# A change to a kernel

A Trainium2 kernel in raw Bass. Each change is traced through the code before it is run; then its result is given, and at the end why.

## The inputs

From the reference program:

~~~python
D_MODEL = 1024
BATCH = 1
SEQ = 256
DEPTH = 2
GRID_W = 64
CTX_LEN = 256
D_INNER = 2 * D_MODEL
SSD_WIDTH = D_INNER // 2
SSD_HEAD_DIM = 64
SSD_HEADS = SSD_WIDTH // SSD_HEAD_DIM
SSD_GROUPS = 2
SSD_STATE = 128
SSD_TAPS = 5
SSD_CHUNK = 128
CONF_WIDTH = D_INNER // 4
CONF_TAPS = 31
SC_WIDTH = D_INNER // 4
SC_TAPS = 3
D_FF = 2816
N_MOD = 9
MACARON_WEIGHT = 0.5
EPS = 1e-6
GN = SSD_GROUPS * SSD_STATE
XBC_WIDTH = SSD_WIDTH + 2 * GN
SSD_IN = XBC_WIDTH + 2 * SSD_HEADS
IN_WIDTH = SSD_IN + SSD_WIDTH + 2 * CONF_WIDTH + 3 * SC_WIDTH
kernel_name = "hybrid_ssd_conformer_shortconv_dit_block"
_drawn_inputs = setup_inputs
def setup_inputs(seed: int = 0) -> dict:
    key = jax.random.key(seed)
    ks = iter(jax.random.split(key, 32))
    nrm = lambda shape, s: jax.random.normal(next(ks), shape, jnp.float32) * s
    L = DEPTH
    dt0 = jnp.exp(jax.random.uniform(next(ks), (L, 2, SSD_HEADS), jnp.float32, np.log(1e-3), np.log(1e-1)))
    return {
        'x': nrm((BATCH, SEQ, D_MODEL), 1.0),
        'c': nrm((BATCH, D_MODEL), 1.0),
        'ctx': nrm((BATCH, CTX_LEN, D_MODEL), 1.0),
        'c_ctx': nrm((D_MODEL,), 1.0),
        'w_mod': nrm((L, D_MODEL, N_MOD * D_MODEL), D_MODEL ** -0.5),
        'b_mod': nrm((L, N_MOD * D_MODEL), 0.02),
        'norm_pre': 1.0 + nrm((L, 3, D_MODEL), 0.05),
        'norm_post': 1.0 + nrm((L, 3, D_MODEL), 0.05),
        'ffn_w_gate': nrm((L, 2, D_MODEL, D_FF), D_MODEL ** -0.5),
        'ffn_w_up': nrm((L, 2, D_MODEL, D_FF), D_MODEL ** -0.5),
        'ffn_w_down': nrm((L, 2, D_FF, D_MODEL), D_FF ** -0.5),
        'w_in': nrm((L, D_MODEL, IN_WIDTH), D_MODEL ** -0.5),
        'ssd_conv_w': nrm((L, SSD_TAPS, XBC_WIDTH), SSD_TAPS ** -0.5),
        'ssd_conv_b': nrm((L, XBC_WIDTH), 0.02),
        'ssd_dt_bias': dt0 + jnp.log(-jnp.expm1(-dt0)),
        'ssd_a_log': jnp.log(jax.random.uniform(next(ks), (L, 2, SSD_HEADS), jnp.float32, 1.0, 16.0)),
        'ssd_d': 1.0 + nrm((L, SSD_HEADS), 0.1),
        'ssd_norm': 1.0 + nrm((L, SSD_WIDTH), 0.05),
        'conf_conv_w': nrm((L, CONF_TAPS, CONF_WIDTH), CONF_TAPS ** -0.5),
        'conf_conv_b': nrm((L, CONF_WIDTH), 0.02),
        'conf_ln_g': 1.0 + nrm((L, CONF_WIDTH), 0.05),
        'conf_ln_b': nrm((L, CONF_WIDTH), 0.02),
        'sc_conv_w': nrm((L, SC_TAPS, SC_WIDTH), SC_TAPS ** -0.5),
        'sc_conv_b': nrm((L, SC_WIDTH), 0.02),
        'w_out': nrm((L, D_INNER, D_MODEL), D_INNER ** -0.5),
    }
def setup_inputs(seed=0):
    import zlib
    import numpy as np
    out = dict(_drawn_inputs(seed))
    spreads = {}
    factors = {'ssd_conv_b': 7.398,
     'ssd_d': 6.263,
     'ssd_norm': 3.129,
     'conf_conv_b': 8.0,
     'conf_ln_g': 5.852,
     'conf_ln_b': 35.163,
     'sc_conv_b': 7.854,
     'ctx': 4.19}
    for name, (base, spread) in spreads.items():
        noise = np.random.default_rng([zlib.crc32(name.encode()), seed]).standard_normal(out[name].shape)
        drawn = base * np.exp(spread * noise) if base else spread * noise
        out[name] = jnp.asarray(drawn.astype(out[name].dtype))
    for name, factor in factors.items():
        out[name] = (out[name] * factor).astype(out[name].dtype)
    return out
~~~

## The kernel

This version passes the check below. Parts that the changes do not touch are left out, as marked.

~~~python
from contextlib import ExitStack
import concourse.bass as bass
from concourse import mybir
F32 = mybir.dt.float32
F32R = mybir.dt.float32r
BF16 = mybir.dt.bfloat16
ALU = mybir.AluOpType
ACT = mybir.ActivationFunctionType
P = 128
CTX = 256
TOK = 512
TT = TOK // P
GRID = 64
EPS = 1e-6
NEG = -1e30
FULL = (0, TOK)
LATENT = (CTX, TOK - CTX)
class Signal:
    def __init__(self, sem):
        self.sem, self.base, self.count = sem, 0, 0
    def inc(self, n=1):
        self.count += n
        return self.sem
    def at(self, k):
        return k + self.base if not isinstance(k, int) or k > 0 else self.base
    def landed(self, k):
        return 16 * k + self.base
    def own(self, but=0):
        return self.count - but
# ... lines 30 to 40 left out
        self.K, self.trips, self.fori = K, end - first, eng.Fori(first, end)
    def __enter__(self):
        self.before = [s.count for s in self.K.signals]
# ... lines 44 to 52 left out
def load_panel(K, sp, slot, src, kn):
    sp.dma_start(K.raw[:, slot, 0:kn, :], src).then_inc(K.raw_full[slot].inc(16), 16)
def weight_hi(K, act, panel_k, slot, half, kn, nth):
    act.wait_ge(K.raw_full[slot].sem, K.raw_full[slot].landed(panel_k))
    act.wait_ge(K.half_done.sem, K.half_done.at(nth - 1))
    ins = K.nc.scalar.activation(K.wh[:, half, 0:kn, :], K.raw[:, slot, 0:kn, half * P:half * P + P],
                                 ACT.Copy)
    ins.then_inc(K.hi_done.inc(), 1)
def weight_lo(K, dve, slot, half, kn, nth):
    dve.wait_ge(K.hi_done.sem, K.hi_done.at(nth + 1))
    ins = K.nc.vector.tensor_tensor(K.wl[:, half, 0:kn, :], K.raw[:, slot, 0:kn, half * P:half * P + P],
                                    r32(K.wh[:, half, 0:kn, :]), ALU.subtract)
    ins.then_inc(K.lo_done.inc(), 1)
def split_ahead_act(K, act):
    act.wait_ge(K.raw_full[0].sem, K.raw_full[0].own())
    act.wait_ge(K.half_done.sem, K.half_done.own())
    for half in range(2):
        ins = K.nc.scalar.activation(K.wh[:, half, :, :], K.raw[:, 0, :, half * P:half * P + P], ACT.Copy)
        ins.then_inc(K.hi_done.inc(), 1)
def split_ahead_dve(K, dve):
    for half in range(2):
        dve.wait_ge(K.hi_done.sem, K.hi_done.own(1 - half))
        ins = K.nc.vector.tensor_tensor(K.wl[:, half, :, :], K.raw[:, 0, :, half * P:half * P + P],
                                        r32(K.wh[:, half, :, :]), ALU.subtract)
        ins.then_inc(K.lo_done.inc(), 1)
def product_half(K, pe, bank, half, kn, xh, xl, tok, first, last, nth, ready=None, after_k=None):
    t0, tn = tok
    pe.wait_ge(K.lo_done.sem, K.lo_done.at(nth + 1))
# ... lines 81 to 86 left out
        ins = K.nc.tensor.matmul(bank[:, 0:tn], K.wl[:, half, k, :], h, start=False, stop=last and k == kn - 1)
# ... lines 88 to 90 left out
def product_first_pair(K, pe, banks, uh, ul, tok):
    t0, tn = tok
# ... lines 93 to 95 left out
        for half, k in ((0, step), (1, step - behind)):
# ... lines 97 to 111 left out
    ins = K.nc.scalar.activation(K.mod_split[:, 0], K.raw_mod[:, :, parity * P:parity * P + P], ACT.Copy)
# ... lines 113 to 115 left out
    ins = K.nc.vector.tensor_tensor(K.mod_split[:, 1], K.raw_mod[:, :, parity * P:parity * P + P],
                                    r32(K.mod_split[:, 0]), ALU.subtract)
# ... lines 118 to 124 left out
        ins = K.nc.tensor.matmul(out, cond, split[:, :, k, :], start=k == 0, stop=k == 7)
    ins.then_inc(K.mod_mm.inc(), 1)
def mod_row(K, dve, panel):
# ... lines 128 to 133 left out
    K.nc.vector.tensor_tensor(rows, rows, parts[:, 1], ALU.add).then_inc(K.mod_row.inc(), 1)
# ... lines 135 to 138 left out
        ins = K.nc.tensor.matmul(K.bank[7][:, 2 * t:2 * t + 2], K.rows[:, t * P:t * P + P], K.fold[:, :],
                                 start=True, stop=True)
    ins.then_inc(K.mod_fold.inc(), 1)
def mod_out(K, dve, layer, q, panel):
    dve.wait_ge(K.mod_fold.sem, K.mod_fold.at(panel + 1))
    bias = K.par[:, layer, 0, bass.ds(q, 2)].unsqueeze(2).to_broadcast([P, 2, 2])
# ... lines 145 to 156 stand in the diff
    ins = K.nc.vector.tensor_scalar(K.ms[:, 0:n], K.bank[5][:, 0:n], 1.0 / width, EPS, ALU.mult, ALU.add)
    ins.then_inc(K.dve_step.inc(), 1)
    dve.wait_ge(K.dve_step.sem, K.dve_step.own())
    K.nc.vector.reciprocal(K.ms[:, 0:n], K.ms[:, 0:n]).then_inc(K.ms_ready.inc(), 1)
    dve.wait_ge(K.rstd_ready.sem, K.rstd_ready.at(nth))
    ins = K.nc.vector.tensor_tensor(
        K.diag[:, 0:n, :], K.ident[:, :].unsqueeze(1).to_broadcast([P, n, P]),
        K.rstd[:, 0:n].unsqueeze(2).to_broadcast([P, n, P]), ALU.mult)
    ins.then_inc(K.diag_ready.inc(), 1)
def rstd_act(K, act, tok, nth):
    n = tok[1] // P
    act.wait_ge(K.ms_ready.sem, K.ms_ready.at(nth))
    K.nc.scalar.activation(K.rstd[:, 0:n], K.ms[:, 0:n], ACT.Sqrt).then_inc(K.rstd_ready.inc(), 1)
def rstd_pe(K, pe, tok, nth):
    n = tok[1]
    pe.wait_ge(K.diag_ready.sem, K.diag_ready.at(nth))
# ... lines 173 to 192 stand in the diff
        un = un_buf[:, j % 2, :]
        act.wait_ge(K.un_ready.sem, K.un_ready.at(j + 1))
        for s in range(2):
            if s * CTX >= t0:
                a = s * CTX - t0
# ... lines 198 to 200 left out
        act.wait_ge(K.act_step.sem, K.act_step.own())
        K.nc.scalar.activation(uh[:, j, t0:t0 + tn], un[:, 0:tn], ACT.Copy).then_inc(K.uh_ready.inc(), 1)
def prenorm_dve(K, dve, layer, which, tok, un_buf, uh, ul):
    t0, tn = tok
    nc = K.nc
    def normed(j):
        dve.wait_ge(K.ul_ready.sem, K.ul_ready.own())
        ins = nc.vector.tensor_tensor(un_buf[:, j % 2, 0:tn], K.res[:, j, t0:t0 + tn], K.bank[6][:, 0:tn], ALU.mult)
        ins.then_inc(K.un_ready.inc(), 1)
    scale = K.mod[:, layer, 8 * (3 * which + 1):8 * (3 * which + 2), :]
    nc.vector.tensor_scalar(K.gain[:, :, :], scale, 1.0, None, ALU.add).then_inc(K.dve_step.inc(), 1)
    dve.wait_ge(K.dve_step.sem, K.dve_step.own())
    g = K.par[:, layer, 0, 72 + 8 * which:80 + 8 * which].unsqueeze(2).to_broadcast([P, 8, 2])
    nc.vector.tensor_tensor(K.gain[:, :, :], K.gain[:, :, :], g, ALU.mult).then_inc(K.dve_step.inc(), 1)
    dve.wait_ge(K.dve_step.sem, K.dve_step.own())
    normed(0)
    for j in range(8):
# ... lines 218 to 220 left out
        ins = nc.vector.tensor_tensor(ul[:, j, t0:t0 + tn], un_buf[:, j % 2, 0:tn], r32(uh[:, j, t0:t0 + tn]), ALU.subtract)
        ins.then_inc(K.ul_ready.inc(), 1)
def post_gain_dve(K, dve, layer, which, weight):
    nc = K.nc
    gate = K.mod[:, layer, 8 * (3 * which + 2):8 * (3 * which + 3), :]
    nc.vector.tensor_scalar(K.pgain[:, :, :], gate, weight, None, ALU.mult).then_inc(K.dve_step.inc(), 1)
# ... lines 227 to 244 stand in the diff
            K.nc.vector.tensor_tensor(y[:, j, 0:tn], y[:, j, 0:tn], K.bank[6][:, 0:tn], ALU.mult).then_inc(K.yr_ready.inc(), 1)
    def add(tiles):
        for j in tiles:
            dve.wait_ge(K.yr_ready.sem, K.yr_ready.at(j + 1))
            ins = K.nc.vector.tensor_tensor(K.res[:, j, t0:t0 + tn], K.res[:, j, t0:t0 + tn], y[:, j, 0:tn], ALU.add)
# ... lines 250 to 258 stand in the diff
    normed(range(6))
    pair(0)
    normed((6, 7))
    add(range(POOL_TILES, 6))
    pair(1)
    add((6, 7))
    pair(2)
    pair(3)
def residual_pool(K, pool, tok, y):
    t0, tn = tok
    for j in range(POOL_TILES):
        pool.wait_ge(K.yr_ready.sem, K.yr_ready.at(j + 1))
        ins = K.nc.gpsimd.tensor_tensor(K.res[:, j, t0:t0 + tn], K.res[:, j, t0:t0 + tn], y[:, j, 0:tn], ALU.add)
        ins.then_inc(K.res_ready.inc(), 1)
def residual_rms_act(K, act, tok, y, nth):
    t0, tn = tok
    for j in range(8):
# ... lines 276 to 279 left out
        ins = K.nc.scalar.activation(y[:, j, 0:tn], K.res[:, j, t0:t0 + tn], ACT.Square)
        ins.then_inc(K.square_ready.inc(), 1)
    rstd_act(K, act, tok, nth)
# ... lines 283 to 295 stand in the diff
                 mod_h=0, mod_layer=0, mod_q=0):
        self.K, self.w, self.parts, self.xh, self.xl, self.tok, self.xtok, self.y = K, w, parts, xh, xl, tok, xtok, y
        self.order = order
        self.halves, self.panels, self.stats, self.norms = halves, panels, stats, norms
        self.mods, self.mod_h, self.mod_layer, self.mod_q = mods, mod_h, mod_layer, mod_q
        self.norm_follows = norm_follows
        self.kstart = [sum(parts[:n]) for n in range(len(parts))]
        self.n_panels = len(order)
        self.first = [p == min(q for q in range(len(order)) if order[q][0] == order[p][0]) for p in range(len(order))]
        self.last = [p == max(q for q in range(len(order)) if order[q][0] == order[p][0]) for p in range(len(order))]
    def src(self, p):
        pair, part = self.order[p]
        return panel_src(self.w, self.kstart[part], self.parts[part], 2 * P * pair), self.parts[part]
    def sp(self, sp, following):
        K = self.K
        for p in range(self.n_panels):
            if p < self.mods // 2:
                load_mod(K, sp, K.w_mod[self.mod_layer], self.mod_q + 2 * p, self.mod_h // 2 + p)
            if p + 2 < self.n_panels:
                src, kn = self.src(p + 2)
            elif p + 2 - self.n_panels < len(following):
                src, kn = following[p + 2 - self.n_panels]
# ... lines 318 to 321 left out
    def pe(self, pe, bank_free, before, ready):
        K, n = self.K, 0
        for p, (pair, part) in enumerate(self.order):
            k0 = self.kstart[part]
            for half in range(2):
# ... lines 327 to 329 left out
                elif self.first[p]:
                    bank_free(pair)
                before(n)
                product_half(K, pe, K.bank[2 * (pair % 2) + half], half, self.parts[part], lambda k: self.xh(k0 + k),
                             lambda k: self.xl(k0 + k), self.xtok, self.first[p], self.last[p], self.halves + n,
                             ready.get(n))
                h = self.mod_h + n
                if n < self.mods:
# ... lines 338 to 353 stand in the diff
            p, half, h = n // 2, n % 2, self.mod_h + n
            if skip <= n < 2 * self.n_panels:
                weight_hi(K, act, self.panels + p // 2, p % 2, half, self.parts[self.order[p][1]], self.halves + n)
# ... lines 357 to 359 left out
                mod_hi(K, act, h - 1, 1 - half, (h - 1) // 2)
# ... lines 361 to 367 stand in the diff
            residual_rms_act(K, act, self.tok, self.y, self.norms + 1)
    def dve(self, dve, skip=0):
        K = self.K
        for n in range(2 * self.n_panels + 2):
# ... lines 372 to 377 stand in the diff
                mod_row(K, dve, (h - 1) // 2 - 1)
            if 1 <= n <= self.mods:
                if half == 1 and (h - 1) // 2 >= 2:
                    self.mod_out(dve, (h - 1) // 2 - 2)
# ... lines 382 to 390 stand in the diff
    nc = K.nc
# ... lines 392 to 394 left out
    t0, tn = tok
# ... lines 396 to 547 left out
class ScanPlan:
# ... lines 549 to 553 left out
    def prev(seq, c, d):
        first = c == 0 if d == 0 else c == 1
# ... lines 556 to 558 left out
XBC_T, Z_T, GRP_T = 12, 8, 4
# ... lines 560 to 590 left out
def mix_in(K, M, layer, last, following):
    nc = K.nc
    plan = ScanPlan(last)
    part = LATENT if last else FULL
    p0, pn = part
    steps_per_half = 2 if last else 4
    with ExitStack() as mem:
        def sb(name, shape, dt=F32):
            return mem.enter_context(nc.sbuf_tensor(f"{name}_{layer}", shape, dt))
# ... lines 600 to 605 left out
        with ExitStack() as early:
            def sb_early(name, shape, dt=F32):
                return early.enter_context(nc.sbuf_tensor(f"{name}_{layer}", shape, dt))
# ... lines 609 to 639 left out
        def _(sp):
            src = K.w_in[layer][:, DT0:DT0 + 32].rearrange("(k p) n -> p k n", p=P)
# ... lines 642 to 663 left out
        def _(pe):
            def scan_steps():
# ... lines 666 to 668 left out
                for seq in plan.seqs:
# ... lines 670 to 700 left out
                    for c in range(CHUNKS):
# ... lines 702 to 729 left out
                        for u in range(8):
# ... lines 731 to 743 left out
                            for i in range(4):
                                h = 4 * (u // 2) + i
                                ins = nc.tensor.matmul(K.bank[4 + g][:, (h - GH * g) * HD:(h - GH * g + 1) * HD], m[:, u % 2, i, :],
                                                       xd[:, c, u % 2, h, :], start=u % 4 == 0 and i == 0, stop=u % 4 >= 2,
                                                       skip_group_check=True)
# ... lines 749 to 762 left out
            for n, (kind, tile) in enumerate(HALVES):
# ... lines 764 to 785 left out
                if n == DT_AT + 4:
# ... lines 787 to 789 left out
                    ins = nc.tensor.matmul(K.bank[4][:, P:2 * P], K.ones[:, :], a[:, :, :, :].rearrange("p t d h -> p (t d h)"),
                                           start=True, stop=True)
                    ins.then_inc(K.cum_ready.inc(), 1)
                if n == LN_MEAN:
                    pe.wait_ge(K.conv_done.sem, K.conv_done.at(GRP_T))
                    for t in range(GRP_T):
                        ins = nc.tensor.matmul(K.bank[7][:, 0:pn], K.ones[:, :], conf[:, t, p0:p0 + pn], start=t == 0, stop=t == GRP_T - 1)
# ... lines 797 to 803 stand in the diff
            flat = lambda ap: ap.rearrange("p t d h -> p (t d h)")
# ... lines 805 to 837 left out
            for n in range(NH + 2):
# ... lines 839 to 843 left out
                if n >= 2:
# ... lines 845 to 858 left out
                    elif kind == "xbc":
                        if tile >= 2:
                            act.wait_ge(K.xbc_conv.sem, K.xbc_conv.at(tile - 1))
                        act.wait_ge(K.xbc_out.sem, K.xbc_out.own())
# ... lines 863 to 867 left out
                if XBC_AT + 3 <= n < XBC_AT + XBC_T + 3:
                    tile = n - 3 - XBC_AT
                    act.wait_ge(K.xbc_conv.sem, K.xbc_conv.at(tile + 1))
                    nc.scalar.activation(M.xbc[:, tile, :], acc[:, tile % 2, :], ACT.Silu).then_inc(K.xbc_out.inc(), 1)
# ... lines 872 to 882 left out
                if n in (LN_SQ, LN_SQ + 1):
                    for t in (0, 1) if n == LN_SQ else (2, 3):
                        act.wait_ge(K.cent_ready.sem, K.cent_ready.at(t + 1))
                        act.wait_ge(K.stat_done.sem, K.stat_done.at(t - 1))
                        ins = nc.scalar.activation(K.sq[:, t % 2, 0:pn], conf[:, t, p0:p0 + pn], ACT.Square)
                        ins.then_inc(K.sq_ready.inc(), 1)
# ... lines 889 to 902 left out
        def _(dve):
            V = nc.vector
            flat = lambda ap: ap.rearrange("p t d h -> p (t d h)")
            def scan_steps():
                dve.wait_ge(K.xbc_out.sem, K.xbc_out.at(XBC_T))
                turns = states = units = offs = gs = 0
                for seq in plan.seqs:
# ... lines 910 to 920 left out
                    for c, d in plan.states[seq]:
                        prev = plan.prev(seq, c, d)
                        target = mid if (c == 0) == (d == 0) else init
                        if prev:
                            dve.wait_ge(K.decay_ready.sem, K.decay_ready.at(1))
                            dve.wait_ge(K.st_ready.sem, K.st_ready.own())
                            ins = V.tensor_tensor(target[:, d, :, :], state[prev][:, d, :, :], bh(etot[:, 2 * seq + c, d, :], HEADS), ALU.mult)
                            ins.then_inc(K.dve_step.inc(), 1)
                            dve.wait_ge(K.dve_step.sem, K.dve_step.own())
# ... lines 930 to 938 left out
                    for c in range(CHUNKS):
# ... lines 940 to 954 left out
                        for u in range(8):
# ... lines 956 to 962 left out
                            if u // 2 % 2 < len(entering) and u % 2 == 1:
                                d = entering[u // 2 % 2]
                                y = ytm[:, GH * g:GH * g + GH, :]
                                first = u // 2 % 2 == 0
# ... lines 967 to 1005 left out
            def conf_next(n):
                if conv and n > FIRST_VALUE[conv[0][0]] + 2:
                    pair, k = conv.pop(0)
# ... lines 1009 to 1011 left out
            for n in range(NH + 2):
# ... lines 1013 to 1019 left out
                if n >= 2:
# ... lines 1021 to 1024 left out
                    if kind == "value" and tile >= 2:
                        dve.wait_ge(K.conv_done.sem, K.conv_done.own())
                        dve.wait_ge(K.dve_step.sem, K.dve_step.own())
                    if kind in ("value", "sc_h"):
                        dve.wait_ge(K.act_read.sem, K.act_read.at(reads(n - 4, "act")))
                        g = gate[:, tile % 2, :]
                        if kind == "value":
                            rows = cpad[:, tile % 2]
                            src, g = (v[:, 0:pn].rearrange("p (r c) -> p r c", c=GRID) for v in (bank, g))
# ... lines 1034 to 1047 left out
                    elif kind == "sc_b":
                        j, buf = tile, tile % 2
                        dve.wait_ge(K.dve_read.sem, K.dve_read.own())
# ... lines 1051 to 1054 left out
                        dve.wait_ge(K.dve_step.sem, K.dve_step.own())
# ... lines 1056 to 1062 left out
                if n == DT_AT + 3:
                    dve.wait_ge(K.dt_out.sem, K.dt_out.own())
# ... lines 1065 to 1067 left out
                    V.tensor_scalar(flat(t_u[:]), flat(t_e[:]), 1.0, None, ALU.add).then_inc(K.dt_u.inc(), 1)
                    dve.wait_ge(K.dt_u.sem, K.dt_u.own())
                    V.tensor_scalar(flat(t_d[:]), flat(t_u[:]), -1.0, None, ALU.add).then_inc(K.dve_step.inc(), 1)
                    dve.wait_ge(K.dve_step.sem, K.dve_step.own())
                    V.tensor_scalar(flat(t_z[:]), flat(t_d[:]), 0.0, None, ALU.is_equal).then_inc(K.dve_step.inc(), 1)
                    dve.wait_ge(K.dve_step.sem, K.dve_step.own())
                    V.tensor_tensor(flat(t_d[:]), flat(t_d[:]), flat(t_z[:]), ALU.add).then_inc(K.dve_step.inc(), 1)
                    dve.wait_ge(K.dve_step.sem, K.dve_step.own())
                    V.reciprocal(flat(t_d[:]), flat(t_d[:])).then_inc(K.dve_step.inc(), 1)
                    dve.wait_ge(K.dve_step.sem, K.dve_step.own())
                    V.tensor_tensor(flat(t_d[:]), flat(t_d[:]), flat(t_e[:]), ALU.mult).then_inc(K.dve_step.inc(), 1)
                    dve.wait_ge(K.dve_step.sem, K.dve_step.own())
                    dve.wait_ge(K.dt_ln.sem, K.dt_ln.at(1))
                    V.tensor_tensor(flat(t_ln[:]), flat(t_ln[:]), flat(t_d[:]), ALU.mult).then_inc(K.dve_step.inc(), 1)
                    dve.wait_ge(K.dve_step.sem, K.dve_step.own())
                    V.tensor_tensor(flat(t_z[:]), flat(t_z[:]), flat(t_e[:]), ALU.mult).then_inc(K.dve_step.inc(), 1)
                    dve.wait_ge(K.dve_step.sem, K.dve_step.own())
                    V.tensor_tensor(flat(t_ln[:]), flat(t_ln[:]), flat(t_z[:]), ALU.add).then_inc(K.dve_step.inc(), 1)
                    dve.wait_ge(K.dve_step.sem, K.dve_step.own())
                    ins = V.scalar_tensor_tensor(flat(dt[:]), raw, 0.0, flat(t_ln[:]), ALU.max, ALU.add)
                    ins.then_inc(K.dve_step.inc(), 1)
                    dve.wait_ge(K.dve_step.sem, K.dve_step.own())
# ... lines 1090 to 1093 left out
                if n == DT_AT + 5:
                    dve.wait_ge(K.cum_ready.sem, K.cum_ready.at(1))
                    V.tensor_copy(flat(cum[:]), K.bank[4][:, 0:P]).then_inc(K.dve_step.inc(), 1)
                    dve.wait_ge(K.dve_step.sem, K.dve_step.own())
                    V.tensor_copy(flat(tot[:]), K.bank[4][:, P:2 * P]).then_inc(K.dve_step.inc(), 1)
                    dve.wait_ge(K.dve_step.sem, K.dve_step.own())
                    V.tensor_scalar(flat(neg[:]), flat(cum[:]), -1.0, None, ALU.mult).then_inc(K.dve_step.inc(), 1)
                    dve.wait_ge(K.dve_step.sem, K.dve_step.own())
# ... lines 1102 to 1124 left out
                if n >= 2 and HALVES[n - 2][0] == "z":
                    tile = HALVES[n - 2][1]
                    dve.wait_ge(K.act_read.sem, K.act_read.at(reads(n - 2, "act")))
                    dve.wait_ge(K.g_ready.sem, K.g_ready.own())
                    y = M.xbc[:, tile, p0:p0 + pn]
                    V.tensor_tensor(y, y, gate[:, tile % 2, 0:pn], ALU.mult).then_inc(K.z_used.inc(), 1)
                if n >= 2 and HALVES[n - 2][0] == "xbc":
# ... lines 1132 to 1134 left out
                    for k in (0, 1, 3, 4):
                        if k:
                            ins.then_inc(K.dve_step.inc(), 1)
                            dve.wait_ge(K.dve_step.sem, K.dve_step.own())
# ... lines 1139 to 1150 left out
def mix_out(K, M, layer, last, following):
    nc = K.nc
    tok = LATENT if last else FULL
    t0, tn = tok
    with ExitStack() as mem:
        def sb(name, shape, dt=F32):
            return mem.enter_context(nc.sbuf_tensor(f"{name}_{layer}", shape, dt))
        xh, xl = sb("out_xh", [P, 16, TOK], F32R), sb("out_xl", [P, 16, TOK], F32R)
        y = sb("mix_y", [P, 8, TOK])
        out = OutProduct(K, K.w_out[layer], (8, 8), MIX_ORDER, lambda k: xh[:, k, :], lambda k: xl[:, k, :],
                         tok, tok, y, 0, 0, 8, 2, True)
        block = mem.enter_context(nc.Block(no_gpsimd_drain=True))
        gain = K.par[:, layer, 2, 100:108]
        conv = lambda i: (M.yc if i < GRP_T else M.ys)[:, i % GRP_T, t0:t0 + tn]
        @block.sync
        def _(sp):
            out.sp(sp, following)
# ... lines 1168 to 1177 stand in the diff
        def _(pool):
            residual_pool(K, pool, tok, y)
        @block.scalar
        def _(act):
# ... lines 1182 to 1190 stand in the diff
            weight_hi(K, act, 0, 1, 1, 8, 3)
            for j in range(8):
                act.wait_ge(K.yn_ready.sem, K.yn_ready.at(j + 1))
                ins = nc.scalar.activation(xh[:, j, t0:t0 + tn], M.xbc[:, j, t0:t0 + tn], ACT.Copy, scale=gain[:, j:j + 1])
# ... lines 1195 to 1199 left out
        def _(dve):
            def normed(j):
                z = M.xbc[:, j, t0:t0 + tn]
                nc.vector.tensor_tensor(z, z, K.bank[6][:, 0:tn], ALU.mult).then_inc(K.yn_ready.inc(), 1)
            for i in range(8):
                dve.wait_ge(K.xh_ready.sem, K.xh_ready.at(i + 1))
                ins = nc.vector.tensor_tensor(xl[:, 8 + i, t0:t0 + tn], conv(i), r32(xh[:, 8 + i, t0:t0 + tn]), ALU.subtract)
# ... lines 1207 to 1213 stand in the diff
            for j in range(8):
                if j < 7:
# ... lines 1216 to 1220 left out
                ins = nc.vector.scalar_tensor_tensor(xl[:, j, t0:t0 + tn], M.xbc[:, j, t0:t0 + tn], gain[:, j:j + 1],
# ... lines 1222 to 1225 left out
def mixer(K, layer, last, following):
    nc = K.nc
    M = Kern()
    with ExitStack() as mem:
        def sb(name, shape, dt=F32):
            return mem.enter_context(nc.sbuf_tensor(f"{name}_{layer}", shape, dt))
        M.xbc = sb("xbc", [P, XBC_T, TOK])
        M.yc, M.ys = sb("yc", [P, GRP_T, TOK]), sb("ys", [P, GRP_T, TOK])
        M.dt = sb("dt_raw", [P, TT, 32])
# ... lines 1235 to 1237 left out
PACKS = 3
# ... lines 1239 to 1256 left out
def opening(K, following):
    nc, I = K.nc, K.inputs
    L = K.layers
    with ExitStack() as mem:
        xt = mem.enter_context(nc.sbuf_tensor("xt", [P, TT, 8 * P], F32))
        pr = mem.enter_context(nc.sbuf_tensor("pr", [P, L * PACKS, P], F32))
        cr = mem.enter_context(nc.sbuf_tensor("cr", [16, P], F32))
        stage = mem.enter_context(nc.sbuf_tensor("stage", [P, 6, 8, 2 * P], F32))
# ... lines 1265 to 1270 stand in the diff
        @block.sync
        def _(sp):
            sp.dma_start(cr[0:8, :], I["c_ctx"].rearrange("(a p) -> a p", p=P)).then_inc(K.cond_in.inc(16), 16)
            sp.dma_start(cr[8:16, :], I["c"][0].rearrange("(a p) -> a p", p=P)).then_inc(K.cond_in.inc(16), 16)
            for pack, row, src in param_rows(K, 0)[1::2]:
                sp.dma_start(pr[row:row + src.shape[0], pack, :], src).then_inc(K.params_in.inc(16), 16)
            for n in range(2):
                load_panel(K, sp, n, panel_src(K.w_mod[0], 0, 8, 2 * P * n), 8)
            for n in range(6):
                src = panel_src(K.w_mod[0], 0, 8, 2 * P * (n + 2))
                sp.dma_start(stage[:, n, :, :], src).then_inc(K.stage_full[n].inc(16), 16)
            for layer in range(1, L):
                for pack, row, src in param_rows(K, layer):
                    dst = pr[row:row + src.shape[0], layer * PACKS + pack, :]
                    sp.dma_start(dst, src).then_inc(K.params_late.inc(16), 16)
# ... lines 1286 to 1295 left out
        def _(pool):
# ... lines 1297 to 1300 left out
            nc.gpsimd.memset(K.ones[:, :], 1.0).then_inc(K.const_step.inc(), 1)
# ... lines 1302 to 1319 left out
        def _(pe):
            def params(layer):
                for n in range(PACKS):
# ... lines 1323 to 1329 left out
                    ins.then_inc(K.turn.inc(), 1)
# ... lines 1331 to 1337 left out
            nc.tensor.transpose(K.bank[0][:, 0:16], cr[:, :], K.ident[0:16, 0:16]).then_inc(K.turn.inc(), 1)
# ... lines 1339 to 1343 left out
            for j in range(8):
                if j >= 4:
                    pe.wait_ge(K.res_ready.sem, K.res_ready.at(j - 3))
                elif j == 0:
                    pe.wait_ge(K.turned.sem, K.turned.at(1 + PACKS))
# ... lines 1349 to 1355 stand in the diff
            mods(8)
            mod_fold(K, pe, 7)
        @block.scalar
        def _(act):
            def params(layer):
                for n in range(PACKS):
                    rows, at = PACK_ROWS[n], layer * PACKS + n
                    act.wait_ge(K.turn.sem, K.turn.at(2 + at + (8 if layer else 0)))
# ... lines 1364 to 1372 left out
            for pack, row, src in param_rows(K, 0)[0::2]:
                act.dma_start(pr[row:row + src.shape[0], pack, :], src).then_inc(K.params_in.inc(16), 16)
            for t in range(TT):
                act.dma_start(xt[:, t, :], x_tiles[t]).then_inc(K.x_in.inc(16), 16)
            act.wait_ge(K.turn.sem, K.turn.at(1))
# ... lines 1378 to 1380 left out
            act.wait_ge(K.act_step.sem, K.act_step.own())
# ... lines 1382 to 1384 left out
            mods(0)
# ... lines 1386 to 1392 stand in the diff
            split_ahead_act(K, act)
        @block.vector
        def _(dve):
# ... lines 1396 to 1398 left out
            ins.then_inc(K.cond_ready.inc(), 1)
# ... lines 1400 to 1406 stand in the diff
                if h % 2 == 0 and h >= 2:
# ... lines 1408 to 1420 left out
def closing(K):
    nc = K.nc
    with ExitStack() as mem:
# ... lines 1424 to 1426 left out
        def _(pe):
            pe.wait_ge(K.res_ready.sem, K.res_ready.own())
            for t in range(2):
                for g in range(2):
# ... lines 1431 to 1434 left out
                    ins.then_inc(K.turn.inc(), 1)
        @block.scalar
        def _(act):
            for n in range(4):
                act.wait_ge(K.turn.sem, K.turn.at(n + 1))
# ... lines 1440 to 1448 left out
def hybrid_block(nc, inputs, out):
    K = Kern()
    K.nc, K.inputs, K.out = nc, inputs, out
    K.layers = inputs["w_mod"].shape[0]
    K.d_ff = inputs["ffn_w_gate"].shape[3]
    K.w_mod, K.w_gate, K.w_up, K.w_down = (inputs[n] for n in ("w_mod", "ffn_w_gate", "ffn_w_up", "ffn_w_down"))
    K.w_in, K.w_out = inputs["w_in"], inputs["w_out"]
    assert inputs["w_mod"].shape[1] == 8 * P and K.d_ff % (2 * P) == 0 and 16 * P < K.d_ff <= 24 * P
    L = K.layers
    with ExitStack() as ctx:
        def sb(name, shape, dt=F32):
            return ctx.enter_context(nc.sbuf_tensor(name, shape, dt))
        K.signals = []
        def signal(name):
            K.signals.append(Signal(ctx.enter_context(nc.semaphore(name))))
            return K.signals[-1]
        K.a_exp = signal("a_exp")
        K.act_read = signal("act_read")
        K.act_step = signal("act_step")
        K.b_ready = signal("b_ready")
        K.b_turned = signal("b_turned")
        K.cb_mm = signal("cb_mm")
        K.cb_ready = signal("cb_ready")
        K.cent_ready = signal("cent_ready")
        K.cond_in = signal("cond_in")
        K.cond_ready = signal("cond_ready")
        K.const_step = signal("const_step")
        K.conv_done = signal("conv_done")
        K.cum_read = signal("cum_read")
        K.cum_ready = signal("cum_ready")
        K.decay_ready = signal("decay_ready")
        K.diag_ready = signal("diag_ready")
        K.diff_ready = signal("diff_ready")
        K.dt_abs = signal("dt_abs")
        K.dt_exp = signal("dt_exp")
        K.dt_ln = signal("dt_ln")
        K.dt_out = signal("dt_out")
        K.dt_raw = signal("dt_raw")
        K.dt_ready = signal("dt_ready")
        K.dt_u = signal("dt_u")
        K.dtw_hi = signal("dtw_hi")
        K.dtw_in = signal("dtw_in")
        K.dtw_ready = signal("dtw_ready")
        K.dve_read = signal("dve_read")
        K.dve_step = signal("dve_step")
        K.e_ready = signal("e_ready")
        K.g_ready = signal("g_ready")
        K.half_done = signal("half_done")
        K.hh_done = signal("hh_done")
        K.hi_done = signal("hi_done")
        K.hl_done = signal("hl_done")
        K.ln_ready = signal("ln_ready")
        K.lo_done = signal("lo_done")
        K.m_ready = signal("m_ready")
        K.mean_ready = signal("mean_ready")
        K.mod_evac = signal("mod_evac")
        K.mod_fold = signal("mod_fold")
        K.mod_hi_done = signal("mod_hi_done")
        K.mod_lo = signal("mod_lo")
        K.mod_mm = signal("mod_mm")
        K.mod_row = signal("mod_row")
        K.mod_row_hi = signal("mod_row_hi")
        K.ms_ready = signal("ms_ready")
        K.off_mm = signal("off_mm")
        K.off_used = signal("off_used")
        K.pads_zero = signal("pads_zero")
        K.params_in = signal("params_in")
        K.params_late = signal("params_late")
        K.pgain_ready = signal("pgain_ready")
        K.prod_done = signal("prod_done")
        K.rb_ready = signal("rb_ready")
        K.res_ready = signal("res_ready")
        K.res_tail = signal("res_tail")
        K.yr_ready = signal("yr_ready")
        K.square_ready = signal("square_ready")
        K.pair_ready = signal("pair_ready")
        K.rstd_ready = signal("rstd_ready")
        K.silu_done = signal("silu_done")
# ... lines 1527 to 1532 stand in the diff
        K.stored = signal("stored")
        K.turn = signal("turn")
        K.turned = signal("turned")
        K.uh_ready = signal("uh_ready")
        K.ul_ready = signal("ul_ready")
        K.un_ready = signal("un_ready")
        K.x_in = signal("x_in")
        K.xbc_conv = signal("xbc_conv")
        K.xbc_out = signal("xbc_out")
        K.xd_ready = signal("xd_ready")
        K.xs_turned = signal("xs_turned")
# ... lines 1544 to 1580 left out
        for layer in range(L):
            last = layer == L - 1
# ... lines 1583 to 1605 left out
~~~

## The check

Each version is built for the chip and then run in the instruction-level simulator with its race detector on. The run must end, and the outputs must be finite and agree with the reference within bounds. A version can fail by a data race, a semaphore race, a deadlock, NaN or inf, wrong values, a read of memory that it has not written, or a refusal by the build. The simulator fills memory that was never written with NaN and refuses most reads of bytes that still belong to an earlier tile.

## Change 1, to the kernel above

~~~diff
--- before.py
+++ after.py
@@ -145,12 +145,19 @@
     ins = K.nc.vector.tensor_tensor(K.mod[:, layer, bass.ds(q, 2), :],
                                     K.bank[7][:, 0:4].rearrange("p (q s) -> p q s", s=2), bias, ALU.add)
     ins.then_inc(K.mod_evac.inc(), 1)
-def stats_pe(K, pe, src, tok, j, n, nth):
-    pe.wait_ge(K.sq_ready.sem, K.sq_ready.at(nth + 1))
+def sums_pe(K, pe, src, tok, first, last):
     for t in range(tok[1] // P):
         ins = K.nc.tensor.matmul(K.bank[5][:, t:t + 1], src[:, t * P:t * P + P], K.ones[:, 0:1],
-                                 start=j == 0 and t == 0, stop=j == n - 1, skip_group_check=True)
+                                 start=first and t == 0, stop=last, skip_group_check=True)
     ins.then_inc(K.stat_done.inc(), 1)
+def pair_sums_dve(K, dve, squares, tok, i, nth):
+    a, b = squares[:, 2 * i, 0:tok[1]], squares[:, 2 * i + 1, 0:tok[1]]
+    dve.wait_ge(K.square_ready.sem, K.square_ready.at(8 * nth + 2 * i + 2))
+    K.nc.vector.tensor_tensor(a, a, b, ALU.add).then_inc(K.pair_ready.inc(), 1)
+def pair_sums_pe(K, pe, squares, tok, nth):
+    for i in range(4):
+        pe.wait_ge(K.pair_ready.sem, K.pair_ready.at(4 * nth + i + 1))
+        sums_pe(K, pe, squares[:, 2 * i, :], tok, i == 0, i == 3)
 def rstd_dve(K, dve, tok, width, stats, nth):
     n = tok[1] // P
     dve.wait_ge(K.stat_done.sem, K.stat_done.at(stats))
@@ -173,20 +180,21 @@
     ins = K.nc.tensor.matmul(K.bank[6][:, 0:n], K.ones[:, :],
                              K.diag[:, 0:n // P, :].rearrange("p t n -> p (t n)"), start=True, stop=True)
     ins.then_inc(K.rb_ready.inc(), 1)
-def next_rms_act(K, act, tok, stats, nth):
+def next_rms_act(K, act, tok, squares, nth):
     t0, tn = tok
+    act.wait_ge(K.turn.sem, K.turn.own())
     for j in range(8):
         act.wait_ge(K.res_ready.sem, K.res_ready.at(j + 1))
-        act.wait_ge(K.stat_done.sem, K.stat_done.at(stats + j - 1))
-        ins = K.nc.scalar.activation(K.sq[:, j % 2, 0:tn], K.res[:, j, t0:t0 + tn], ACT.Square)
-        ins.then_inc(K.sq_ready.inc(), 1)
+        ins = K.nc.scalar.activation(squares[:, j, 0:tn], K.res[:, j, t0:t0 + tn], ACT.Square)
+        ins.then_inc(K.square_ready.inc(), 1)
     rstd_act(K, act, tok, nth)
-def next_rms_pe(K, pe, tok, stats, nth):
-    for j in range(8):
-        stats_pe(K, pe, K.sq[:, j % 2, :], tok, j, 8, stats + j)
+def next_rms_pe(K, pe, tok, squares, nth):
+    pair_sums_pe(K, pe, squares, tok, 0)
     rstd_pe(K, pe, tok, nth)
-def next_rms_dve(K, dve, tok, stats, nth):
-    rstd_dve(K, dve, tok, 1024, stats + 8, nth)
+def next_rms_dve(K, dve, tok, squares, nth):
+    for i in range(4):
+        pair_sums_dve(K, dve, squares, tok, i, 0)
+    rstd_dve(K, dve, tok, 1024, 4, nth)
 def prenorm_act(K, act, layer, which, tok, un_buf, uh):
     t0, tn = tok
     for j in range(8):
@@ -227,18 +235,24 @@
     dve.wait_ge(K.dve_step.sem, K.dve_step.own())
     g = K.par[:, layer, 0, 96 + 8 * which:104 + 8 * which].unsqueeze(2).to_broadcast([P, 8, 2])
     nc.vector.tensor_tensor(K.pgain[:, :, :], K.pgain[:, :, :], g, ALU.mult).then_inc(K.pgain_ready.inc(), 1)
-def post_tile_act(K, act, bank, j, tok, y, stats):
+def post_tile_act(K, act, bank, j, tok, y):
     t0, tn = tok
-    if stats + j >= 2:
-        act.wait_ge(K.stat_done.sem, K.stat_done.at(stats + j - 1))
-    K.nc.scalar.activation(K.sq[:, j % 2, 0:tn], bank[:, 0:tn], ACT.Square).then_inc(K.sq_ready.inc(), 1)
+    if j >= 2:
+        act.wait_ge(K.sq_added.sem, K.sq_added.at(j - 1))
+    K.nc.scalar.activation(K.sq[:, min(j, 1), 0:tn], bank[:, 0:tn], ACT.Square).then_inc(K.sq_ready.inc(), 1)
     for s in range(2):
         if s * CTX >= t0:
             a = s * CTX - t0
             ins = K.nc.scalar.activation(y[:, j, a:a + CTX], bank[:, a:a + CTX], ACT.Copy, scale=K.pgain[:, j, s:s + 1])
     ins.then_inc(K.y_ready.inc(), 1)
+def post_tile_dve(K, dve, j, tok):
+    dve.wait_ge(K.sq_ready.sem, K.sq_ready.at(j + 1))
+    if j >= 2:
+        dve.wait_ge(K.sq_added.sem, K.sq_added.at(j - 1))
+    total, more = K.sq[:, 0, 0:tok[1]], K.sq[:, 1, 0:tok[1]]
+    K.nc.vector.tensor_tensor(total, total, more, ALU.add).then_inc(K.sq_added.inc(), 1)
 POOL_TILES = 5
-def residual_dve(K, dve, tok, y, stats, nth, norm_follows):
+def residual_dve(K, dve, tok, y, stats, nth, norm_follows, norms_before):
     t0, tn = tok
     def normed(tiles):
         for j in tiles:
@@ -250,9 +264,7 @@
             ins.then_inc(K.res_tail.inc(), 1)
     def pair(i):
         if norm_follows:
-            dve.wait_ge(K.square_ready.sem, K.square_ready.at(2 * i + 2))
-            ins = K.nc.vector.tensor_tensor(y[:, 2 * i, 0:tn], y[:, 2 * i, 0:tn], y[:, 2 * i + 1, 0:tn], ALU.add)
-            ins.then_inc(K.pair_ready.inc(), 1)
+            pair_sums_dve(K, dve, y, tok, i, norms_before)
     rstd_dve(K, dve, tok, 1024, stats, nth)
     dve.wait_ge(K.y_ready.sem, K.y_ready.at(8))
     dve.wait_ge(K.rb_ready.sem, K.rb_ready.at(nth))
@@ -283,13 +295,8 @@
 def residual_rms_dve(K, dve, tok, stats, nth):
     split_ahead_dve(K, dve)
     rstd_dve(K, dve, tok, 1024, stats + 4, nth)
-def residual_rms_pe(K, pe, tok, y, nth):
-    for i in range(4):
-        pe.wait_ge(K.pair_ready.sem, K.pair_ready.at(i + 1))
-        for t in range(tok[1] // P):
-            ins = K.nc.tensor.matmul(K.bank[5][:, t:t + 1], y[:, 2 * i, t * P:t * P + P], K.ones[:, 0:1],
-                                     start=i == 0 and t == 0, stop=i == 3, skip_group_check=True)
-        ins.then_inc(K.stat_done.inc(), 1)
+def residual_rms_pe(K, pe, tok, y, nth, norms_before):
+    pair_sums_pe(K, pe, y, tok, norms_before)
     rstd_pe(K, pe, tok, nth)
 class OutProduct:
     def __init__(self, K, w, parts, order, xh, xl, tok, xtok, y, halves, panels, stats, norms, norm_follows, mods=0,
@@ -338,16 +345,14 @@
                     mod_mm(K, pe, h, half, h // 2, K.mod_split)
                 if half == 1 and 2 <= h and n <= self.mods:
                     mod_fold(K, pe, h // 2 - 1)
-                if self.last[p] and pair >= 1:
-                    stats_pe(K, pe, K.sq[:, half, :], self.tok, j - 2, 8, self.stats + j - 2)
                 n += 1
         if self.mods:
             mod_fold(K, pe, (self.mod_h + self.mods) // 2 - 1)
-        for j in (6, 7):
-            stats_pe(K, pe, K.sq[:, j % 2, :], self.tok, j, 8, self.stats + j)
+        pe.wait_ge(K.sq_added.sem, K.sq_added.at(7))
+        sums_pe(K, pe, K.sq[:, 0, :], self.tok, True, True)
         rstd_pe(K, pe, self.tok, self.norms)
         if self.norm_follows:
-            residual_rms_pe(K, pe, self.tok, self.y, self.norms + 1)
+            residual_rms_pe(K, pe, self.tok, self.y, self.norms + 1, self.norms - 1)
     def act(self, act, skip=0):
         K = self.K
         for n in range(2 * self.n_panels + 2):
@@ -361,7 +366,7 @@
             if n >= 2 and self.last[p - 1]:
                 j = 2 * self.order[p - 1][0] + half
                 act.wait_ge(K.half_done.sem, K.half_done.at(self.halves + n - 1))
-                post_tile_act(K, act, K.bank[2 * (j // 2 % 2) + j % 2], j, self.tok, self.y, self.stats)
+                post_tile_act(K, act, K.bank[2 * (j // 2 % 2) + j % 2], j, self.tok, self.y)
         rstd_act(K, act, self.tok, self.norms)
         if self.norm_follows:
             split_ahead_act(K, act)
@@ -372,6 +377,8 @@
             p, half, h = n // 2, n % 2, self.mod_h + n
             if skip <= n < 2 * self.n_panels:
                 weight_lo(K, dve, p % 2, half, self.parts[self.order[p][1]], self.halves + n)
+            if n >= 2 and self.last[p - 1] and self.order[p - 1][0] + half:
+                post_tile_dve(K, dve, 2 * self.order[p - 1][0] + half, self.tok)
             if 1 <= n <= self.mods:
                 mod_lo(K, dve, h - 1, 1 - half)
             if half == 1 and h - 1 >= 2 and n <= self.mods + 1 and self.mods:
@@ -382,9 +389,9 @@
         if self.mods:
             for back in (2, 1):
                 self.mod_out(dve, (self.mod_h + self.mods) // 2 - back)
-        residual_dve(K, dve, self.tok, self.y, self.stats + 8, self.norms, self.norm_follows)
+        residual_dve(K, dve, self.tok, self.y, self.stats + 1, self.norms, self.norm_follows, self.norms - 1)
         if self.norm_follows:
-            residual_rms_dve(K, dve, self.tok, self.stats + 8, self.norms + 1)
+            residual_rms_dve(K, dve, self.tok, self.stats + 1, self.norms + 1)
     def mod_out(self, dve, panel):
         mod_out(self.K, dve, self.mod_layer, self.mod_q + 2 * panel - self.mod_h, panel)
 def feed_forward(K, layer, which, tok, mod_layer, mod_q, mods_loop, mods_down, following):
@@ -797,7 +804,8 @@
                     ins.then_inc(K.mean_ready.inc(), 1)
                 if n in (LN_SQ, LN_SQ + 1):
                     for t in (0, 1) if n == LN_SQ else (2, 3):
-                        stats_pe(K, pe, K.sq[:, t % 2, :], part, t, GRP_T, t)
+                        pe.wait_ge(K.sq_ready.sem, K.sq_ready.at(t + 1))
+                        sums_pe(K, pe, K.sq[:, t % 2, :], part, t == 0, t == GRP_T - 1)
             rstd_pe(K, pe, part, 1)
         @block.scalar
         def _(act):
@@ -1168,10 +1176,8 @@
         @block.tensor
         def _(pe):
             def norm(n):
-                if n in (1, 2):
-                    for j in range(4 * n - 4, 4 * n):
-                        stats_pe(K, pe, K.sq[:, j % 2, :], tok, j, 8, j)
-                elif n == 3:
+                if n == 3:
+                    pair_sums_pe(K, pe, y, tok, 0)
                     rstd_pe(K, pe, tok, 1)
             out.pe(pe, lambda pair: None, norm, {0: (K.xl_ready, 0), 4: (K.xl_ready, 8)})
         @block.gpsimd
@@ -1182,9 +1188,8 @@
             for i in range(8):
                 nc.scalar.activation(xh[:, 8 + i, t0:t0 + tn], conv(i), ACT.Copy).then_inc(K.xh_ready.inc(), 1)
             for j in range(8):
-                act.wait_ge(K.stat_done.sem, K.stat_done.at(j - 1))
-                ins = nc.scalar.activation(K.sq[:, j % 2, 0:tn], M.xbc[:, j, t0:t0 + tn], ACT.Square)
-                ins.then_inc(K.sq_ready.inc(), 1)
+                ins = nc.scalar.activation(y[:, j, 0:tn], M.xbc[:, j, t0:t0 + tn], ACT.Square)
+                ins.then_inc(K.square_ready.inc(), 1)
                 if j == 3:
                     weight_hi(K, act, 0, 1, 0, 8, 2)
             rstd_act(K, act, tok, 1)
@@ -1207,7 +1212,9 @@
                 ins.then_inc(K.xl_ready.inc(), 1)
             post_gain_dve(K, dve, layer, 1, 1.0)
             weight_lo(K, dve, 1, 0, 8, 2)
-            rstd_dve(K, dve, tok, 8 * P, 8, 1)
+            for i in range(4):
+                pair_sums_dve(K, dve, y, tok, i, 0)
+            rstd_dve(K, dve, tok, 8 * P, 4, 1)
             weight_lo(K, dve, 1, 1, 8, 3)
             dve.wait_ge(K.rb_ready.sem, K.rb_ready.at(1))
             normed(0)
@@ -1265,6 +1272,7 @@
         split = mem.enter_context(nc.sbuf_tensor("mod_split", [P, 4, 2, 8, P], F32R))
         block = mem.enter_context(nc.Block(no_gpsimd_drain=True))
         x_tiles = [I["ctx"][0, t * P:(t + 1) * P, :] for t in range(2)] + [I["x"][0, t * P:(t + 1) * P, :] for t in range(2)]
+        squares = xt[:, :, :].rearrange("p t (h n) -> p (t h) n", n=TOK)
         def raw_mod(h):
             panel = K.raw[:, h // 2] if h < 4 else stage[:, h // 2 - 2]
             return panel[:, :, h % 2 * P:h % 2 * P + P]
@@ -1349,7 +1357,7 @@
                 for t in range(TT):
                     ins = nc.tensor.transpose(K.bank[j % 4][:, t * P:t * P + P], xt[:, t, j * P:j * P + P], K.ident[:, :])
                 ins.then_inc(K.turn.inc(), 1)
-            next_rms_pe(K, pe, FULL, 0, 1)
+            next_rms_pe(K, pe, FULL, squares, 1)
             pe.wait_ge(K.params_late.sem, K.params_late.at(16 * (L - 1) * len(param_rows(K, 0))))
             for layer in range(1, L):
                 params(layer)
@@ -1386,7 +1394,7 @@
             for j in range(8):
                 act.wait_ge(K.turn.sem, K.turn.at(2 + PACKS + j))
                 nc.scalar.activation(K.res[:, j, :], K.bank[j % 4][:, :], ACT.Copy).then_inc(K.res_ready.inc(), 1)
-            next_rms_act(K, act, FULL, 0, 1)
+            next_rms_act(K, act, FULL, squares, 1)
             for layer in range(1, L):
                 params(layer)
             mods(8)
@@ -1400,7 +1408,7 @@
             dve.wait_ge(K.turned.sem, K.turned.at(1 + PACKS))
             for h in range(16):
                 if h == 8:
-                    next_rms_dve(K, dve, FULL, 0, 1)
+                    next_rms_dve(K, dve, FULL, squares, 1)
                 dve.wait_ge(K.mod_hi_done.sem, K.mod_hi_done.at(h + 1))
                 ins = nc.vector.tensor_tensor(split[:, h % 4, 1], raw_mod(h), r32(split[:, h % 4, 0]), ALU.subtract)
                 ins.then_inc(K.mod_lo.inc(), 1)
@@ -1527,6 +1535,7 @@
         K.small_in = signal("small_in")
         K.small_seen = signal("small_seen")
         K.sq_ready = signal("sq_ready")
+        K.sq_added = signal("sq_added")
         K.st_ready = signal("st_ready")
         K.stat_done = signal("stat_done")
         K.state_mm = signal("state_mm")
~~~

### Trace

1. Hunks, in order.
- `stats_pe` becomes `sums_pe` (no wait, flags `first`/`last`). New `pair_sums_dve` and `pair_sums_pe` use `square_ready`, `pair_ready`, `stat_done` and `bank[5]`.
- `next_rms_*` square into eight tiles of `squares` and add pairs; ACT gains `turn.own()`.
- `post_tile_act` writes `K.sq[:, min(j, 1)]` under the new `sq_added`; `post_tile_dve` adds slot 1 into slot 0.
- `residual_dve` and `residual_rms_pe` take `norms_before`.
- `OutProduct.pe` does one `sums_pe` after `sq_added.at(7)`; the DVE count becomes `stats + 1`.
- `mix_in` inlines the `sq_ready` wait.
- `mix_out` squares into `y`, with pair sums. The constructor line keeps `0, 0, 8, 2, True`.
- `opening`: `squares` is a view of `xt`.
- New semaphore `sq_added`.

2. Opening, reuse of `xt`. The shape `[P, 4, 1024]` becomes `[P, 8, 512]`; 4·2 = 8 tiles, as the loop needs. Can the squares overwrite bytes that PE still transposes? ACT copied tile 7 after `turn.at(2 + PACKS + 7)` = 12, which is the count after 1 + 3 + 8 increments, so all transposes of `xt` are complete. The new line is `act.wait_ge(K.turn.sem, K.turn.own())`. The PE body is traced before the ACT body, and it includes `params(layer)` for layer 1, which increments `turn` three more times. `own()` returns `self.count`, so the wait is for 15 (plus any earlier count), not 12. ACT's own `params` agrees: `2 + at + 8` with `at` = 3..5 gives 13..15.

3. Following that wait. PE order is: the transposes, `next_rms_pe`, then `params(1)`. `next_rms_pe` starts with `pair_ready.at(1)`. `pair_ready` comes from DVE's `pair_sums_dve`, which waits on `square_ready.at(2)`. `square_ready` comes from ACT's squares, which stand behind `turn >= 15`. Increments 13 to 15 of `turn` come from `params(1)` on PE, behind `next_rms_pe`. Is the order of tracing as assumed? `split_ahead_act` waits on `half_done.own()` from ACT and `split_ahead_dve` on `hi_done.own(1 - half)`, which need the producer bodies already traced; that is consistent with bodies traced in the written order. `closing` uses `res_ready.own()` on PE for earlier blocks. The handling of `base` between blocks is left out. The printed `params` of PE shows `ins.then_inc(K.turn.inc(), 1)` at line 1330, inside the `n` loop, and `L` = 2, so `range(1, L)` runs once. If bodies were traced in another order with ACT before PE, `own()` would be 0 and the wait harmless, but `hi_done.own(1 - half)` on DVE and `raw_full[0].own()` on ACT show producers written earlier being counted: sync, then PE, ACT, DVE. The cycle is ACT → PE `params(1)` → PE `pair_ready` wait → DVE → ACT squares. It holds on every schedule.

4. What runs before that point. ACT does its DMAs, `params(0)`, `mods(0)` and the eight `res` copies, all unchanged. DVE runs `h` = 0..7 unchanged, then stops at `square_ready.at(2)`. PE stops at `pair_ready.at(1)`. None of the new accesses executes before the ACT wait, so no new race or NaN can come first.

5. The rest of the opening, if the wait were met. Squares give `square_ready` 1..8; pairs wait 2, 4, 6, 8; PE waits 1..4 and gives `stat_done` 1..4; `rstd_dve` waits 4. The counts agree. The new DVE add has two SBUF inputs from partition 0, in fp32, which is legal.

6. `post_tile` in the out product. j = 0 writes slot 0 and j = 1 writes slot 1, with `sq_ready` 1 and 2. DVE skips j = 0 through `order + half` = 0. At j = 1 it waits `sq_ready` 2 and gives `sq_added` 1. ACT at j = 2 waits `sq_added.at(1)` before it overwrites slot 1; DVE at j = 2 waits `sq_ready` 3 and `sq_added` 1. At j = 7 ACT waits 6, DVE gives 7, and PE waits 7. This assumes tiles finish in order 0..7; `MIX_ORDER` and the other order lists are left out. The single group has `start` at t = 0 only, and later columns find their bits clear and overwrite, as the Trainium skill, "PSUM — Partial Sum Buffer", states for disjoint columns.

7. `mix_out`, the `stats` argument. The prenorm now gives four `stat_done` increments, down from eight. The out product's single `sums_pe` gives the fifth, and the following norm gives 6..9. The constructor, printed as unchanged at line 1160, passes `stats` = 8, so `residual_dve` calls `rstd_dve` with `stat_done.at(9)`. Increments 6..9 come from `residual_rms_pe`, which stands behind `rstd_pe(K, pe, self.tok, self.norms)`, and that waits for `diag_ready.at(2)`. That `diag_ready` comes from the same `rstd_dve`, after its wait for 9. This is a second cycle, and `residual_rms_dve` would wait for 13, which is never reached.

8. `mix_out`, the other counts. `norms_before` = 2 − 1 = 1, so the pair waits are `square_ready` 10..16 and `pair_ready` 5..8, after eight and four from the prenorm; these match. `y` is written by squares, then by `post_tile_act`. PE reads `y` at n = 3, and the ACT write of tile j waits on `half_done` of a later half on PE. The order holds if the first last panel comes after n = 3, which `{4: (K.xl_ready, 8)}` suggests but the unseen order list decides. `sq_ready` now starts at 0 in this block, matching `at(j + 1)`.

9. Feed-forward and `mix_in`. The `OutProduct` call in `feed_forward` is left out, so its `stats` and `norms` cannot be checked. In `mix_in` the inlined wait `sq_ready.at(t + 1)` and the flags equal the old `stats_pe` with `j` = `nth` = t and `n` = 4. One more semaphore is a small growth.

10. Weighing. The earliest finding is the `turn.own()` wait in the opening, which counts PE increments that lie behind the squares it blocks; it is certain on every schedule if `own()` sees the full PE count. Should that count be smaller, the unchanged `stats` = 8 in `mix_out` closes another cycle in layer 0, also on every schedule. No new access before these points was found unordered. The forecast is a deadlock, first met in the opening.

Verdict before the run: it deadlocks (chance of passing: 2 in 100).

### Result

The version deadlocked.

~~~text
DeadlockException: Deadlock detected!
simulate(): machine quiescent with 48 timeline(s) still parked — deadlock:
  core 0 I-271: parked on SemWait { wait: SyncWait { sync_type: semaphore, id: 159, ant_name: Some("pair_ready"), wait_mode: sem_ge_imm, wait_value: Some(1), wait_reg: None }, receive_overhead_ns: 29 }
  core 0 I-466: parked on SemWait { wait: SyncWait { sync_type: semaphore, id: 170, ant_name: Some("turn"), wait_mode: sem_ge_imm, wait_value: Some(15), wait_reg: None }, receive_overhead_ns: 4 }
  core 0 I-559: parked on SemWait { wait: SyncWait { sync_type: semaphore, id: 158, ant_name: Some("square_ready"), wait_mode: sem_ge_imm, wait_value: Some(2), wait_reg: None }, receive_overhead_ns: 7 }
[cut]
~~~

## Trying a fix

Steps 2 and 3 found it: I-466 waits for `turn` 15, I-271 for `pair_ready` 1, I-559 for `square_ready` 2. The `res` copies already wait for 12, so the line goes. Step 7's `stats` of 8 in `mix_out` must become 4.

~~~diff
--- before.py
+++ after.py
@@ -183,5 +183,4 @@
 def next_rms_act(K, act, tok, squares, nth):
     t0, tn = tok
-    act.wait_ge(K.turn.sem, K.turn.own())
     for j in range(8):
         act.wait_ge(K.res_ready.sem, K.res_ready.at(j + 1))
@@ -1167,5 +1166,5 @@
         y = sb("mix_y", [P, 8, TOK])
         out = OutProduct(K, K.w_out[layer], (8, 8), MIX_ORDER, lambda k: xh[:, k, :], lambda k: xl[:, k, :],
-                         tok, tok, y, 0, 0, 8, 2, True)
+                         tok, tok, y, 0, 0, 4, 2, True)
         block = mem.enter_context(nc.Block(no_gpsimd_drain=True))
         gain = K.par[:, layer, 2, 100:108]
~~~

ACT reaches the squares after `turn` 12, which covers the last transpose that reads `xt`, so the reuse stays ordered without the wait for 15. In `mix_out` the DVE waits become 4, 5 and 9, equal to the four, one and four increments of `stat_done`. The risk lies in left-out lines: the `stats` and `norms` of the `feed_forward` call and the order of tiles in `MIX_ORDER`. Values of 0 and 1 there are likely, so a pass is expected. Chance of passing: 83 in 100.

The patched version passed the check.

The run confirms that the opening and `mix_out` both end with the two edits, with no race found by the simulator; the patched version was not run on a chip. The patch cures both faults and gives up no part of the squares or pair sums. The edit of `stats` was not run alone, so it is not proven by itself. The forecast's 0 and 1 for `feed_forward` were a guess at left-out lines.

## Why change 1 failed

The rule that decides the case comes from the code: `own()` returns `self.count`, all that has been traced so far, so here, with the PE body already traced, the wait also asks for increments that the producer issues after the work which the wait blocks. Before the change `next_rms_act` had no such wait, and ACT's wait before its copy of tile 7 already covered the last transpose of `xt`.

The second fault, found by reading, has its own rule: an offset such as `stats` has to equal the increments that come before the product in the block. It was right at 8 while the prenorm gave one `stat_done` per tile; the pair sums give four.

A chip would hang too: the cycle holds on every schedule, and the Trainium skill, "Debugging Trainium Hangs", lists unsatisfiable semaphore waits as a cause of hangs.

The trace in hindsight. Steps 2 and 3 decided it: the count for `turn.own()` and the cycle through `pair_ready` match the printed waits.

The printed value of 15 settles the doubt of steps 3 and 10, which rested on an inferred tracing order and on the left-out handling of `base`. The failing run never reached the second fault, step 7; the patched version passes `stats` = 4 and no longer has it. Steps 6 and 8 rested on the left-out order lists, and step 9 left the `feed_forward` call unchecked. The patched version leaves those lines alone, and the simulator met no fault in them.

To carry over. When a wait takes its value from a running count such as `own()`, recount the producer's whole traced body and check that no counted increment lies behind work that the wait blocks. When a change alters how many increments a phase gives, recount the constants that callers pass as offsets.
